# A change to a kernel

A Trainium2 kernel in raw Bass. Each change is traced through the code before it is run; then its result is given, and at the end why.

## The inputs

From the reference program:

~~~python
D_MODEL = 1024
BATCH = 1
SEQ = 1024
DEPTH = 1
CHUNK = 64
D_MIX = D_MODEL
D_A = D_MIX // 2
H_A = 4
C_A = D_A // H_A
MIX_BLOCK = 128
D_B = D_MIX - D_A
HEAD_DIM = 64
H_B = D_B // HEAD_DIM
KV_B = 2
GQA = H_B // KV_B
WINDOW = 128
WIN_CHUNKS = WINDOW // CHUNK
N_BUCKETS = 32
MAX_DISTANCE = 128
IN_WIDTH = 2 * D_A + D_B + 2 * KV_B * HEAD_DIM
D_FF = -(-8 * D_MODEL // (3 * 256)) * 256
EPS = 1e-6
NEG = -1e30
kernel_name = "hybrid_sgu_swa_sink_t5_trunk"
_drawn_inputs = setup_inputs
def setup_inputs(seed: int = 0) -> dict:
    key = jax.random.key(seed)
    ks = jax.random.split(key, 18)
    f32 = jnp.float32
    nrm = lambda k, shape, s: jax.random.normal(k, shape, f32) * s
    return {
        "x": nrm(ks[0], (BATCH, SEQ, D_MODEL), 1.0),
        "mix_norm_g": 1.0 + nrm(ks[1], (DEPTH, D_MODEL), 0.05),
        "w_in": nrm(ks[2], (DEPTH, D_MODEL, IN_WIDTH), D_MODEL ** -0.5),
        "sgu_ln_g": 1.0 + nrm(ks[3], (DEPTH, D_A), 0.05),
        "sgu_ln_b": nrm(ks[4], (DEPTH, D_A), 0.02),
        "sgu_w": nrm(ks[5], (DEPTH, H_A, MIX_BLOCK, MIX_BLOCK), MIX_BLOCK ** -0.5),
        "sgu_b": 1.0 + nrm(ks[6], (DEPTH, H_A, MIX_BLOCK), 0.1),
        "sinks": nrm(ks[7], (DEPTH, H_B), 0.5),
        "rel_bias": nrm(ks[8], (N_BUCKETS, H_B), 0.5),
        "group_norm_g": 1.0 + nrm(ks[9], (DEPTH, D_MIX), 0.05),
        "w_out": nrm(ks[10], (DEPTH, D_MIX, D_MODEL), D_MIX ** -0.5),
        "ffn_norm_g": 1.0 + nrm(ks[11], (DEPTH, D_MODEL), 0.05),
        "w_gate": nrm(ks[12], (DEPTH, D_MODEL, D_FF), D_MODEL ** -0.5),
        "w_up": nrm(ks[13], (DEPTH, D_MODEL, D_FF), D_MODEL ** -0.5),
        "w_down": nrm(ks[14], (DEPTH, D_FF, D_MODEL), D_FF ** -0.5),
        "final_norm_g": 1.0 + nrm(ks[15], (D_MODEL,), 0.05),
    }
def setup_inputs(seed=0):
    import zlib
    import numpy as np
    out = dict(_drawn_inputs(seed))
    spreads = {}
    factors = {'sgu_ln_g': 11.454, 'sgu_ln_b': 27.865, 'sinks': 46.696, 'sgu_b': 3.105}
    for name, (base, spread) in spreads.items():
        noise = np.random.default_rng([zlib.crc32(name.encode()), seed]).standard_normal(out[name].shape)
        drawn = base * np.exp(spread * noise) if base else spread * noise
        out[name] = __import__('jax').numpy.asarray(drawn.astype(out[name].dtype))
    for name, factor in factors.items():
        out[name] = (out[name] * factor).astype(out[name].dtype)
    return out
~~~

## The kernel

This version passes the check below. Parts that the changes do not touch are left out, as marked.

~~~python
import concourse.bass as bass
from concourse import mybir
from contextlib import ExitStack
def bucket_runs(chunk, window, n_buckets, max_distance):
    nb = n_buckets // 2
    exact = nb // 2
    assert max_distance == exact * 2 ** ((nb - exact) // 2)
    def bucket(rel):
        n = abs(rel)
        far = n if n < exact else min(exact + (n * n // (exact * exact)).bit_length() - 1, nb - 1)
        return (nb if rel > 0 else 0) + far
    runs = []
    for at, rel in enumerate(range(1 - window, chunk)):
# ... lines 14 to 18 left out
def hybrid_trunk_layer(nc, x, xT, mix_gT, w_in, sgu_ln_g, sgu_ln_b, sgu_w, sgu_b, sinks, rel_bias,
                       group_norm_g, w_out, ffn_norm_g, w_gate, w_up, w_down, final_norm_g, out):
    F32, F32R = mybir.dt.float32, mybir.dt.float32r
    ALU, ACT, AX = mybir.AluOpType, mybir.ActivationFunctionType, mybir.AxisListType
    P = 128
    ROWS, D = x.shape
    T = ROWS // P
    K = D // P
    DA = sgu_ln_g.shape[0]
    HA = sgu_w.shape[0]
    NBUCK, HB = rel_bias.shape
    DH = (D - DA) // HB
    KV = 2
    G = HB // KV
# ... lines 33 to 39 left out
    EPS, NEG = 1e-6, -1e30
# ... lines 41 to 43 left out
    assert T == 8 and K == 8 and HA == 4 and G == 4 and D == 2 * C and DA == C
    BASE = -(-(nc.sbuf_usable_end - nc.sbuf_bytes_remaining) // 64) * 64
    def at(name, kb, shape, dtype=F32):
        n = 4
        for s in shape[1:]:
            n *= s
        offset = BASE + int(kb * 1024)
        assert offset + n <= nc.sbuf_usable_end, name
        return nc.alloc_sbuf_tensor_at(name, shape, dtype, offset=offset)
# ... lines 53 to 57 left out
    v_sb = [at(f"v_sb{s}", 112 + 2 * s, [P, DA]) for s in range(4)]
# ... lines 59 to 64 left out
    vn = at("vn", 168, [P, T, DA])
    bsB = at("bsB", 188, [P, HA, P])
    sgu_raw = at("sgu_raw", 190, [P, HA, P])
    ya_raw = [at(f"ya_raw{s}", 186 + 2 * s, [P, C]) for s in range(2)]
    roots = [at("roots0", 184, [P, C]), at("roots1", 190, [P, C])]
    kT, vT = at("kT", 192, [P, CH + ROWS]), at("vT", 196.25, [P, CH + ROWS])
    ident = at("ident", 200.5, [P, P])
    small = at("small", 201, [P, 256])
    sgu_wT, Bc = at("sgu_wT", 202, [P, HA, P]), at("Bc", 204, [P, HA, P])
    NV = K + 2 * HA
    vecs, ones = at("vecs", 206, [NV, P]), at("ones", 206.5, [P, P])
    qT = [at("qT0", 168, [P, NCH // 2, G, CH]), at("qT1", 0, [P, NCH // 2, G, CH])]
    V2 = at("V2", 176, [P, NCH, KV, DH])
    bias = at("bias", 188, [P, KV, 2, WIN])
    S = at("S", 8, [P, KV, 2, 2, WIN])
# ... lines 80 to 85 stand in the diff
    woB_raw = [at(f"woB_raw{j}", 144 + 4 * j, [P, D]) for j in range(4)]
    xr = [at(f"xr{s}", a, [P, D]) for s, a in enumerate((160, 164, 26))]
    x2n = at("x2n", 196.25, [P, D])
    ffn_gB = at("ffn_gB", 202, [P, D])
    x2_sq_last = at("x2_sq_last", 16, [P, D])
    QT = HT
    B11 = at("B11", 128, [P, QT, 2, 4, P], F32R)
    B21 = at("B21", 144, [P, QT, 2, 4, P], F32R)
    T14_raw, T14_lo = at("T14_raw", 96, [P, QT, 2, 4, P]), at("T14_lo", 96, [P, QT, 2, 4, P], F32R)
    T23_raw, T23_lo = at("T23_raw", 112, [P, QT, 2, 4, P]), at("T23_lo", 112, [P, QT, 2, 4, P], F32R)
    B22_raw, B22_lo = at("B22_raw", 0, [P, QT, 4, P]), at("B22_lo", 0, [P, QT, 4, P], F32R)
    COMBO_RAW = {"T1": T14_raw[:, :, 0], "T4": T14_raw[:, :, 1], "T2": T23_raw[:, :, 0], "T3": T23_raw[:, :, 1], "B22": B22_raw[:]}
# ... lines 98 to 122 left out
    rb_hi = [at(f"rb_hi{n}", a + 6, [P, C], F32R) for n, a in enumerate(SLOTS_AT)]
    Y = at("Y", 32, [P, T, D])
    fin_g = at("fin_g", 168, [P, D])
    junk = at("junk", 172, [P, D])
    c0 = [0]
    def cols(n):
        c0[0] += n
        assert c0[0] <= 256
        return small[:, c0[0] - n:c0[0]]
    gains = cols(NV)
    grp_g, ln_g, ln_b = gains[:, 0:K], gains[:, K:K + HA], gains[:, K + HA:NV]
# ... lines 134 to 140 stand in the diff
    late = at("late", 207, [P, 64])
    ssq2, ms2, rstd2 = late[:, 0:T], late[:, T:2 * T], late[:, 2 * T:3 * T]
    ssq_f, ms_f, rstd_f = late[:, 3 * T:4 * T], late[:, 4 * T:5 * T], late[:, 5 * T:6 * T]
    ssq_h, ms_h = late[:, 6 * T:6 * T + HT], late[:, 6 * T + HT:7 * T]
    bias_dram = nc.dram_tensor("bias_by_offset", [CH, HB, KW], F32, kind="Internal")
    x2_dram = nc.dram_tensor("x2_rows", [T, P, D], F32, kind="Internal")
    a_dram = {n: nc.dram_tensor(f"act_{n}", [IT, P, C], F32, kind="Internal") for n in ("A11", "A12", "A22", "S1", "S2", "S3", "S4")}
    wT_dram = nc.dram_tensor("w_down_T", [IT, 4, P, C], F32, kind="Internal")
    xt = x.rearrange("(t p) d -> t p d", p=P)
    assert tuple(xT.shape) == (2, K, P, C) and tuple(mix_gT.shape) == (P, K)
    ot = out.rearrange("(t p) d -> t p d", p=P)
# ... lines 152 to 156 left out
    COL = {"k": 2 * DA + HB * DH, "v": 2 * DA + HB * DH + KV * DH}
# ... lines 158 to 160 left out
    UNITS += [(f"q{t}", h) for h in range(2) for t in range(G)]
# ... lines 162 to 201 left out
    with ExitStack() as ctx:
        ps = ctx.enter_context(nc.psum_tensor("ps", [P, 8, C], F32))
        def sem(name):
            return ctx.enter_context(nc.semaphore(name))
        ident_set, ident_ready, consts_ready, zero_ready = (sem(n) for n in ("ident_set", "ident_ready", "consts_ready", "zero_ready"))
        wv0_in, rel_in, setup_in, ffng_in, fin_in = (
            sem(n) for n in ("wv0_in", "rel_in", "setup_in", "ffng_in", "fin_in"))
        bias_out, bias_in, rel_built = sem("bias_out"), sem("bias_in"), sem("rel_built")
        setup_T, gains_ready, wT_copied, wT_ready, rowsum_done, Bc_ready, sinks_ready = (
            sem(n) for n in ("setup_T", "gains_ready", "wT_copied", "wT_ready", "rowsum_done", "Bc_ready", "sinks_ready"))
        x_in = [sem(f"x_in{s}") for s in range(4)]
        x_sq, x_mse, x_rstd, rstd_T, roots_ready, hT_hi_ready, hT_ready = (
            sem(n) for n in ("x_sq", "x_mse", "x_rstd", "rstd_T", "roots_ready", "hT_hi_ready", "hT_ready"))
        block_in = [sem(f"block_in{k}") for k in range(K)]
        LOADED = [16 if k == 0 else 32 for k in range(K)]
        wv_hi_ready, wv_split = sem("wv_hi_ready"), sem("wv_split")
        va_done, v_ready, v_bn, v_stats, v_mse, v_rstd, vn_ready = (
            sem(n) for n in ("va_done", "v_ready", "v_bn", "v_stats", "v_mse", "v_rstd", "vn_ready"))
        raw_in = [sem(f"raw_in{s}") for s in range(2)]
        item_hi, item_split, unit_done, unit_out = (sem(n) for n in ("item_hi", "item_split", "unit_done", "unit_out"))
        mix_done, ya_mixed, u_ready, ya_mul, ya_hi_ready, ya_ready, ya_T, ya_squared, ssqA_ready, msA_ready, rA_ready = (
            sem(n) for n in ("mix_done", "ya_mixed", "u_ready", "ya_mul", "ya_hi_ready", "ya_ready", "ya_T", "ya_squared",
                             "ssqA_ready", "msA_ready", "rA_ready"))
        vwin_T, vwin_ready = sem("vwin_T"), sem("vwin_ready")
# ... lines 226 to 233 stand in the diff
        x2_stored = [sem(f"x2_stored{s}") for s in range(3)]
        out_done, out_added, x2_sq, ms2_ready, rstd2_ready, x2n_ready, h2_T, h2_ready = (
            sem(n) for n in ("out_done", "out_added", "x2_sq", "ms2_ready", "rstd2_ready", "x2n_ready", "h2_T",
                             "h2_ready"))
        A11_in, A12_in, A2_in = ([sem(f"{n}_in{m}") for m in range(2)] for n in ("A11", "A12", "A2"))
        w_hi_ready, w_split, w_summed = sem("w_hi_ready"), sem("w_split"), sem("w_summed")
        T2_raw, T4_raw, combo_raw, combo_hi, combo_ready = (sem(n) for n in ("T2_raw", "T4_raw", "combo_raw", "combo_hi", "combo_ready"))
        prod_done, copied, c_summed, silu_done, a_ready, a_summed = (
            sem(n) for n in ("prod_done", "copied", "c_summed", "silu_done", "a_ready", "a_summed"))
        A11_out = [sem(f"A11_out{n}") for n in range(2)]
        A22_out, A12_S_out = sem("A22_out"), sem("A12_S_out")
        wd_in, wd_summed, wd_out = sem("wd_in"), sem("wd_summed"), sem("wd_out")
        step_in = [sem(f"step_in{n}") for n in range(NSLOT)]
        y_in, step_hi, step_split, step_done, prod_out, y_added = (
            sem(n) for n in ("y_in", "step_hi", "step_split", "step_done", "prod_out", "y_added"))
        half_sq, half_mse = sem("half_sq"), sem("half_mse")
        x2n_half = sem("x2n_half")
        ssq_ready, fin_mse, fin_rstd, fin_ready, stored = (sem(n) for n in ("ssq_ready", "fin_mse", "fin_rstd", "fin_ready", "stored"))
        block = ctx.enter_context(nc.Block())
        @block.sync
        def _(sp):
# ... lines 255 to 262 left out
            def item_load(n):
# ... lines 264 to 269 left out
                else:
                    col = COL[c] if c in COL else (0 if c[0] == "u" else 2 * DA) + int(c[1]) * P
                    if c[0] == "q":
                        src = [w_in_k[:, :, 2 * DA + g * G * DH + int(c[1]) * DH:2 * DA + g * G * DH + (int(c[1]) + 1) * DH] for g in range(KV)]
# ... lines 274 to 278 left out
            for k in range(K):
                sp.dma_start(wv_raw[k // 2][:, k % 2, :], w_in_k[:, k, DA:2 * DA]).then_inc(block_in[k] if k else wv0_in, 16)
# ... lines 281 to 283 left out
            sp.dma_start(vecs[0:HA, :], group_norm_g[0:DA].rearrange("(k p) -> k p", p=P)).then_inc(setup_in, 16)
            sp.dma_start(vecs[HA:K, :].rearrange("t (g d) -> t g d", g=KV),
                         group_norm_g[DA:D].rearrange("(g t d) -> t g d", g=KV, t=G)).then_inc(setup_in, 16)
# ... lines 287 to 318 left out
            for t in range(G):
                for g in range(KV):
                    row = DA + (g * G + t) * DH
# ... lines 322 to 343 left out
            for r in range(T):
# ... lines 345 to 354 left out
                if r == 5:
# ... lines 356 to 360 left out
                    sp.wait_ge(pv_done, T)
# ... lines 362 to 481 left out
        def _(pool):
            nc.gpsimd.memset(ident[:], 0.0).then_inc(ident_set, 1)
            nc.gpsimd.memset(minus_half, -0.5).then_inc(consts_ready, 1)
            pool.wait_ge(ident_set, 1)
            nc.gpsimd.affine_select(out=ident[:], in_=ident[:], compare_op=ALU.not_equal, fill=1.0, base=0,
                                    pattern=[[-1, P]], channel_multiplier=1).then_inc(ident_ready, 1)
            def root(src, ms, dst, n, mse, done, value):
                nc.gpsimd.tensor_scalar(ms, src, 1.0 / n, EPS, ALU.mult, ALU.add).then_inc(mse, 1)
                pool.wait_ge(mse, value)
                nc.gpsimd.tensor_tensor(dst, ms, minus_half[:, 0:dst.shape[1]], ALU.pow).then_inc(done, 1)
            def x_roots(h):
                cs = slice(HT * h, HT * h + HT)
                pool.wait_ge(x_sq, HT * h + HT)
                root(ssq_x[:, cs], ms_x[:, cs], rstd_x[:, cs], D, x_mse, x_rstd, h + 1)
            def v_root(r):
                pool.wait_ge(v_stats, r + 1)
                nc.gpsimd.tensor_scalar(ms_v[:, r:r + 1], mv_v[:, 2 * r + 1:2 * r + 2], EPS, None, ALU.add).then_inc(v_mse, 1)
                pool.wait_ge(v_mse, r + 1)
                nc.gpsimd.tensor_tensor(rstd_v[:, r:r + 1], ms_v[:, r:r + 1], minus_half[:, 0:1], ALU.pow).then_inc(v_rstd, 1)
            pool.wait_ge(consts_ready, 1)
            nc.gpsimd.memset(ones[:], 1.0).then_inc(zero_ready, 1)
# ... lines 503 to 518 left out
            root(ssqA, msA, rA, DA, msA_ready, rA_ready, 1)
            def w_sum(i, n, m):
                sub = nc.gpsimd.tensor_tensor
                if n == "S1":
# ... lines 523 to 525 left out
                    sub(w_r["P5", m][:], A21s[m][:], A22s[m][:], ALU.add).then_inc(w_summed, 1)
# ... lines 527 to 530 left out
                    else:
                        pool.wait_ge(A12_in[m], 32)
                    pool.wait_ge(w_summed, summed_at(i, "S1", m))
                    sub(w_r["P6", m][:], w_r["P5", m][:], (w_r["P1", m] if i else A11x[m])[:], ALU.subtract).then_inc(w_summed, 1)
                elif n == "S3":
                    if i:
                        pool.wait_ge(prod_done, done_at(i - 1, "P7", m))
                    sub(w_r["P7", m][:], (w_r["P1", m] if i else A11x[m])[:], A21s[m][:], ALU.subtract).then_inc(w_summed, 1)
                else:
                    pool.wait_ge(A12_in[m], 16 * (i + 2))
                    if i:
                        pool.wait_ge(prod_done, done_at(i - 1, "P3", m))
# ... lines 543 to 550 stand in the diff
                        w_sum(0, n, m)
# ... lines 552 to 557 stand in the diff
                n = 4 * q
                pool.wait_ge(wd_in, 32 * (q + 1))
                for d, x, y in ((1, 1, 0), (3, 3, 1), (2, 2, 3), (0, 3, 0)):
                    nc.gpsimd.tensor_tensor(wd[:, d, :], wd[:, x, :], wd[:, y, :], ALU.subtract).then_inc(wd_summed, 1)
                    n += 1
                    pool.wait_ge(wd_summed, n)
            def a_sums(i):
                pool.wait_ge(a_ready, 4 * i + 3)
                if i:
                    pool.wait_ge(A12_S_out, 80 * i)
                nc.gpsimd.tensor_tensor(Q1[:], U2[:], U5[:], ALU.add).then_inc(a_summed, 1)
                if i:
# ... lines 570 to 579 left out
            root(ssq2[:, T - 1:T], ms2[:, T - 1:T], rstd2[:, T - 1:T], D, ms2_ready, rstd2_ready, T)
# ... lines 581 to 596 left out
            for r in range(HT):
                pool.wait_ge(ssq_ready, r + 1)
                root(ssq_f[:, r:r + 1], ms_f[:, r:r + 1], rstd_f[:, r:r + 1], D, fin_mse, fin_rstd, r + 1)
            pool.wait_ge(half_sq, HT)
            nc.gpsimd.tensor_scalar(ms_h, ssq_h, 1.0 / D, EPS, ALU.mult, ALU.add).then_inc(half_mse, 1)
            pool.wait_ge(half_mse, 1)
            for r in range(HT, T):
                pool.wait_ge(ssq_ready, r + 1)
                nc.gpsimd.tensor_scalar(ms_f[:, r:r + 1], ssq_f[:, r:r + 1], 1.0 / D, ms_h[:, r - HT:r - HT + 1], ALU.mult, ALU.add).then_inc(fin_mse, 1)
                pool.wait_ge(fin_mse, r + 1)
                nc.gpsimd.tensor_tensor(rstd_f[:, r:r + 1], ms_f[:, r:r + 1], minus_half[:, 0:1], ALU.pow).then_inc(fin_rstd, 1)
        @block.tensor
        def _(pe):
            mm = nc.tensor.matmul
            def split_mm(dst, lhs, rhs, start, stop, onto=False):
                mm(dst, lhs[0], rhs[0], start=start, stop=False, skip_group_check=onto)
                mm(dst, lhs[0], rhs[1], start=False, stop=False, skip_group_check=onto)
                return mm(dst, lhs[1], rhs[0], start=False, stop=stop, skip_group_check=onto)
# ... lines 615 to 623 left out
            def roots_T(h):
                pe.wait_ge(x_rstd, h + 1)
                pe.wait_ge(v_ready, HT * h + 3 + h)
                for t in range(HT):
                    r = HT * h + t
                    last = nc.tensor.transpose(ps[:, ROOT_BANK[h], t * P:(t + 1) * P], rstd_x[:, r:r + 1].to_broadcast([P, P]), ident[:])
                last.then_inc(rstd_T, 1)
            pe.wait_ge(ident_ready, 1)
            for n in range(WARM):
                nc.tensor.transpose(ps[:, 0, 0:P], ident[:], ident[:])
            pe.wait_ge(hT_hi_ready, 1)
            pe.wait_ge(wv_hi_ready, 1)
            for t in range(HT):
                mm(ps[:, t, :], hT_hi[0][:, 0, t * P:(t + 1) * P], wv_hi[:, 0], start=True, stop=False)
            pe.wait_ge(wv_split, 1)
            for t in range(HT):
                mm(ps[:, t, :], hT_hi[0][:, 0, t * P:(t + 1) * P], wv_lo[:, 0], start=False, stop=False)
            pe.wait_ge(hT_ready, 1)
            for t in range(HT):
                mm(ps[:, t, :], hT_lo[0][:, 0, t * P:(t + 1) * P], wv_hi[:, 0], start=False, stop=False)
            for k in range(1, K):
                gate_block(0, k)
                if k == 5:
                    pe.wait_ge(setup_in, 112)
                    for h in range(HA):
                        last = nc.tensor.transpose(ps[:, 5, h * P:(h + 1) * P], sgu_raw[:, h, :], ident[:])
                    last.then_inc(setup_T, 1)
                    nc.tensor.transpose(ps[:, 4, 0:NV], vecs[:], ident[0:NV, 0:NV]).then_inc(setup_T, 1)
            pe.wait_ge(gains_ready, 1)
            pe.wait_ge(wT_copied, 1)
            for k in range(K):
                gate_block(1, k)
                if k == 4:
# ... lines 657 to 659 left out
                    mm(ps[:, 3, :], ones[:], sgu_wT[:].rearrange("q h p -> q (h p)"), start=True, stop=True).then_inc(rowsum_done, 1)
# ... lines 661 to 672 left out
            def spatial(m):
# ... lines 674 to 679 left out
                for t in range(HT):
                    last = mm(ps[:, MIX_BANK[m % 2], t * P:(t + 1) * P], vn[:, HT * half + t, h * P:(h + 1) * P], sgu_wT[:, h, :], start=True, stop=True)
                last.then_inc(mix_done, 1)
            def ya_rows(m):
# ... lines 684 to 686 left out
                for t in range(HT):
                    last = nc.tensor.transpose(ps[:, 4 + m % 2, t * P:(t + 1) * P], ya_raw[m % 2][:, t * P:(t + 1) * P], ident[:])
                last.then_inc(ya_T, 1)
            def value_windows(w):
# ... lines 691 to 694 left out
                for c in range(4):
                    a = (4 * w + c) * CH
                    last = nc.tensor.transpose(ps[:, 3 + w, c * P:(c + 1) * P], vT[:, a:a + WIN], ident[:])
# ... lines 698 to 716 left out
            def logits(r):
# ... lines 718 to 724 left out
                for ci in range(2):
                    c = 2 * r + ci
                    for tp in range(2):
                        for g in range(KV):
                            rows = slice(g * DH, (g + 1) * DH)
                            q = qT[r // HT][rows, c % (NCH // 2), 2 * tp:2 * tp + 2, :].rearrange("p t q -> p (t q)")
                            last = mm(ps[:, 3 + g, (2 * ci + tp) * P:(2 * ci + tp + 1) * P], q, kT[rows, c * CH:c * CH + WIN],
                                      start=True, stop=True)
                last.then_inc(logits_done, 1)
            def probs_T(r, ci):
                pe.wait_ge(pn_ready, r + 1)
                if ci == 1:
                    pe.wait_ge(pT_ready, 2 * r + 1)
                for g in range(KV):
                    for tp in range(2):
                        last = nc.tensor.transpose(ps[:, 5, (2 * g + tp) * P:(2 * g + tp + 1) * P], S[:, g, ci, tp, :], ident[:])
                last.then_inc(p_T, 1)
# ... lines 742 to 758 stand in the diff
            unit(NQ1 + 2)
            probs_T(0, 0)
            unit(NQ1 + 3)
            probs_T(0, 1)
            logits(1)
            values(0)
            def out_unit(r, n):
                u = out_at(r, n) - 1
                h = n % 2
                if u >= 3:
                    pe.wait_ge(out_added, u - 2)
                elif u < 2:
                    pe.wait_ge(unit_out, NU - 1 + u)
                if n < 2:
                    lhs = [ya[:, r, hl] for hl in range(2)]
                    rhs = (woA_hi, woA_lo)
                else:
                    pe.wait_ge(yb_ready, r + 1)
                    lhs = [yb[r % 2][:, hl] for hl in range(2)]
                    rhs = (woB_hi, woB_lo)
                cs = slice(h * C, (h + 1) * C)
                for k in range(4):
                    if n == 2 and r == 0:
                        pe.wait_ge(woB_split, k + 1)
                    last = split_mm(ps[:, u % 3, :], (lhs[0][:, k, :], lhs[1][:, k, :]), (rhs[0][:, k, cs], rhs[1][:, k, cs]), k == 0, k == 3)
                last.then_inc(out_done, 1)
            def h2_transposed(r, kh):
                if r == T - 1 and kh == 0:
                    pe.wait_ge(x2n_half, 1)
                else:
                    pe.wait_ge(x2n_ready, r + 1)
                if r == T - 2 and kh:
                    pe.wait_ge(out_added, out_at(T - 2, 3))
                elif r == T - 1:
                    pe.wait_ge(out_added, out_at(T - 1, 2 + kh))
                elif r or kh:
                    pe.wait_ge(h2_ready, 2 * r + kh)
                for k in range(4):
                    a = (4 * kh + k) * P
# ... lines 798 to 815 stand in the diff
                    if 0 < r < T - 2:
                        h2_transposed(r - 1, 0)
                    out_unit(r + 1, 1)
                    if r == T - 2:
                        h2_transposed(r - 1, 0)
                    values(r + 1)
                    if 0 < r < T - 2:
                        h2_transposed(r - 1, 1)
# ... lines 824 to 832 stand in the diff
                    if p in ("P1", "P2"):
                        pe.wait_ge(h2_ready, 2 * HT)
                    else:
                        pe.wait_ge(combo_ready, HT + ("P6", "P5", "P7", "P3", "P4").index(p))
                if p == "P1":
                    if i >= 2 and m == 0:
                        pe.wait_ge(silu_done, 4 * (i - 2) + 4)
                    if i >= 2 and m == 1:
                        pe.wait_ge(a_ready, 4 * (i - 2) + 4)
                    if i == 0 and m == 0:
                        pe.wait_ge(s_added, 2 * T + 1)
                    if i == 1:
                        pe.wait_ge(h2_ready, 2 * T)
                elif p == "P2":
                    if i:
                        pe.wait_ge(c_summed, 6 * (i - 1) + 1 + m)
# ... lines 849 to 855 stand in the diff
                    if i:
                        pe.wait_ge(c_summed, 6 * (i - 1) + 5 + m)
                    else:
                        pe.wait_ge(h2_ready, 2 * T)
                elif p == "P7":
                    pe.wait_ge(copied, 6 * i + 3 + m)
                elif p == "P3":
                    pe.wait_ge(copied, 6 * i + 5 + m)
                else:
                    pe.wait_ge(c_summed, 6 * i + 3 + m)
                dst = ps[:, bank(i, p, m), :].rearrange("p (t n) -> p t n", n=P)
# ... lines 867 to 907 left out
        def _(act_e):
            actv = nc.scalar.activation
            def square(r):
                act_e.wait_ge(x_in[r % 4], 16 * (r // 4 + 1))
                actv(xs[r % 4][:], xs[r % 4][:], ACT.Square, accum_out=ssq_x[:, r:r + 1]).then_inc(x_sq, 1)
            def xT_block(h, k):
                act_e.wait_ge(block_in[k], LOADED[k] + 16 * h)
                actv(hT_hi[h][:, k, :], hT_raw[h][:, k, :], ACT.Copy).then_inc(hT_hi_ready, 1)
            def wv_block(k):
# ... lines 917 to 920 left out
                actv(wv_hi[:, k, :], wv_raw[k // 2][:, k % 2, :], ACT.Copy, scale=mix_g[:, k:k + 1]).then_inc(wv_hi_ready, 1)
            def gated_rows(r):
# ... lines 923 to 926 left out
                actv(v_sb[r % 4][:], ps[:, r, :], ACT.Gelu_apprx_tanh, scale=rstd_x[:, r:r + 1]).then_inc(v_ready, 1)
            ARRIVED = [0, 0]
            def item(c):
# ... lines 930 to 932 left out
                if c[0] == "A":
# ... lines 934 to 937 left out
                    actv(woA_hi[:, m, :], raw[n % 2][:], ACT.Copy, scale=grp_g[:, m:m + 1]).then_inc(item_hi, 1)
                else:
# ... lines 940 to 943 left out
                    for k in range(K):
                        last = actv(w_hi[SLOT[c]][:, k, :], raw[n % 2][:, k * P:(k + 1) * P], ACT.Copy, scale=mix_g[:, k:k + 1])
# ... lines 946 to 966 left out
            def roots_copy(h):
# ... lines 968 to 970 left out
                actv(roots[h][:], ps[:, ROOT_BANK[h], :], ACT.Copy).then_inc(roots_ready, 1)
# ... lines 972 to 975 left out
            def u_gelu(m):
                act_e.wait_ge(unit_out, NU0 + m + 1)
                u = ps[:, (NU0 + m) % 2, :]
                actv(u, u, ACT.Gelu_apprx_tanh).then_inc(u_ready, 1)
            def ya_hi_rows(m):
# ... lines 981 to 984 left out
                actv(ya[:, HT * half:HT * half + HT, 0, h, :], ya_raw[m % 2][:].rearrange("p (t n) -> p t n", n=P), ACT.Copy).then_inc(ya_hi_ready, 1)
            def ya_square(m):
                h, half = m // 2, m % 2
                act_e.wait_ge(ya_T, m + 1)
                for t in range(HT):
                    part, r = ps[:, 4 + m % 2, t * P:(t + 1) * P], HT * half + t
                    last = actv(part, part, ACT.Square, accum_out=ssq_ya[:, h * T + r:h * T + r + 1])
# ... lines 992 to 1004 left out
            def probabilities(r):
                act_e.wait_ge(negm_ready, r + 1)
                for g in range(KV):
                    for ci in range(2):
                        for tp in range(2):
                            n = 4 * g + 2 * ci + tp
                            last = actv(S[:, g, ci, tp, :], S[:, g, ci, tp, :], ACT.Exp, bias=neg_m[:, n:n + 1], accum_out=den[:, n:n + 1])
                    if g == 0:
                        yield
                last.then_inc(p_ready, 1)
                act_e.wait_ge(sinkd_ready, r + 1)
                actv(sink_e, sink_d, ACT.Exp).then_inc(sinke_ready, 1)
                yield
            def probs_to_sbuf(r, ci):
                act_e.wait_ge(p_T, 2 * r + ci + 1)
                if r:
                    act_e.wait_ge(pv_done, r)
                actv(pT[:, ci, :], ps[:, 5, :], ACT.Copy).then_inc(pT_ready, 1)
# ... lines 1023 to 1029 stand in the diff
                act_e.wait_ge(ybraw_ready, r + 1)
                if r >= 2:
# ... lines 1032 to 1039 stand in the diff
                    act_e.wait_ge(unit_done, NU)
                actv(woB_hi[:, t, :], woB_raw[t][:], ACT.Copy, scale=grp_g[:, HA + t:HA + t + 1]).then_inc(woB_hi_ready, 1)
            def x2_square(r):
                act_e.wait_ge(out_added, out_at(r, 3))
                if r and r < T - 1:
                    act_e.wait_ge(h2_T, 2 * r)
                actv((x2n if r < T - 1 else x2_sq_last)[:], xr[r % 3][:], ACT.Square, accum_out=ssq2[:, r:r + 1]).then_inc(x2_sq, 1)
            def h2_split(r, kh):
                flat = "p k n -> p (k n)"
                act_e.wait_ge(h2_T, 2 * r + kh + 1)
                src = ps[:, H2_BANK[r, kh], :]
                if r < HT:
                    actv((B11, B21)[kh][:, r, 0].rearrange(flat), src, ACT.Copy)
                    actv(T14_raw[:, r, kh].rearrange(flat), src, ACT.Copy).then_inc(combo_raw, 1)
                else:
                    dst = B22_raw[:, r - HT] if kh else T23_raw[:, r - HT, 1]
                    actv(dst.rearrange(flat), src, ACT.Copy).then_inc(combo_raw, 1)
            def T2_hi(t):
                act_e.wait_ge(T2_raw, t + 1)
                if t == 0:
                    act_e.wait_ge(pv_done, T)
                    act_e.wait_ge(p_T, 2 * T)
                actv(COMBO_HI["T2"][:, t].rearrange("p k n -> p (k n)"), T23_raw[:, t, 0].rearrange("p k n -> p (k n)"), ACT.Copy).then_inc(combo_hi, 1)
            def combo_to_hi(n):
                act_e.wait_ge(out_done, 4 * T)
                act_e.wait_ge(h2_ready, 2 * T - 2 if n == "T1" else 2 * T)
                actv(COMBO_HI[n].rearrange("p t k n -> p t (k n)"), COMBO_RAW[n].rearrange("p t k n -> p t (k n)"), ACT.Copy).then_inc(combo_hi, 1)
            def weight_hi(i, p, m):
# ... lines 1068 to 1082 left out
                actv(w_h[p, m][:], src[:], ACT.Copy).then_inc(w_hi_ready, 1)
# ... lines 1084 to 1127 left out
            def copy_product(i, n):
                p, m = (("P1", 0), ("P1", 1), ("P6", 0), ("P6", 1), ("P5", 0), ("P5", 1))[n]
                act_e.wait_ge(prod_done, done_at(i, p, m))
                if i == 0 and n == 0:
                    act_e.wait_ge(out_done, 4 * T)
                if n == 0:
                    dst = G1
                    if i:
                        act_e.wait_ge(a_ready, 4 * i - 3)
                elif n == 1:
                    dst = U1[i % 2]
                    if i >= 2:
# ... lines 1140 to 1146 stand in the diff
                        act_e.wait_ge(a_ready, 4 * i - 1)
                elif n == 3:
                    dst = U2
                    if i:
                        act_e.wait_ge(A12_S_out, 80 * i)
                elif n == 4:
                    dst = G5
                    if i:
                        act_e.wait_ge(a_ready, 4 * i)
                else:
                    dst = U5
# ... lines 1158 to 1162 left out
                actv(dst[:], ps[:, bank(i, p, m), :], ACT.Copy).then_inc(copied, 1)
            def gate_silu(i, n):
                if n < 3:
                    g = (G1, G5, G2)[n]
                    act_e.wait_ge(c_summed, 6 * i + 2 * n + 1)
                    actv(g[:], g[:], ACT.Silu).then_inc(silu_done, 1)
                else:
                    act_e.wait_ge(prod_done, done_at(i, "P4", 0))
                    act_e.wait_ge(a_ready, 4 * i + 2)
                    actv(G5[:], ps[:, bank(i, "P4", 0), :], ACT.Silu).then_inc(silu_done, 1)
            def step_to_hi(s):
                n = s % NSLOT
                act_e.wait_ge(step_in[n], 32 * (s // NSLOT + 1))
                actv(ra_hi[n][:], ra[n][:], ACT.Copy).then_inc(step_hi, 1)
                actv(rb_hi[n][:], rb[n][:], ACT.Copy).then_inc(step_hi, 1)
# ... lines 1178 to 1235 left out
            def row_square(r):
                if r < HT:
# ... lines 1238 to 1241 left out
                    actv(junk[:], Y[:, r, :], ACT.Square, accum_out=ssq_f[:, r:r + 1]).then_inc(ssq_ready, 1)
                else:
                    act_e.wait_ge(y_added, HT * (len(PR) - 1) + r - HT + 1)
                    act_e.wait_ge(ssq_ready, r)
                    actv(junk[:, 0:C], Y[:, r, 0:C], ACT.Square, accum_out=ssq_f[:, r:r + 1]).then_inc(ssq_ready, 1)
            for s in range(4, NSTEP):
                step_to_hi(s)
            for r in range(HT, T):
# ... lines 1250 to 1255 left out
                actv(junk[:, C:D], Y[:, r, C:D], ACT.Square, accum_out=ssq_h[:, r - HT:r - HT + 1]).then_inc(half_sq, 1)
# ... lines 1257 to 1259 left out
        def _(dve):
            tt, ts, stt = nc.vector.tensor_tensor, nc.vector.tensor_scalar, nc.vector.scalar_tensor_tensor
# ... lines 1262 to 1265 left out
            def wv_block(k):
                dve.wait_ge(wv_hi_ready, k + 1)
                stt(wv_lo[:, k, :], wv_raw[k // 2][:, k % 2, :], mix_g[:, k:k + 1], wv_hi[:, k, :].bitcast(F32), ALU.mult, ALU.subtract).then_inc(wv_split, 1)
# ... lines 1269 to 1275 left out
            def v_centre(r):
                dve.wait_ge(v_rstd, r + 1)
                ts(vn[:, r, :], v_sb[r % 4][:], mv_v[:, 2 * r:2 * r + 1], rstd_v[:, r:r + 1], ALU.subtract, ALU.mult).then_inc(vn_ready, 1)
            def item(c):
                n = ITEMS.index(c)
                dve.wait_ge(item_hi, n + 1)
                if c[0] == "A":
                    m = int(c[1])
                    stt(woA_lo[:, m, :], raw[n % 2][:], grp_g[:, m:m + 1], woA_hi[:, m, :].bitcast(F32), ALU.mult, ALU.subtract).then_inc(item_split, 1)
                else:
                    s = SLOT[c]
                    for k in range(K):
                        last = stt(w_lo[s][:, k, :], raw[n % 2][:, k * P:(k + 1) * P], mix_g[:, k:k + 1], w_hi[s][:, k, :].bitcast(F32), ALU.mult, ALU.subtract)
# ... lines 1289 to 1295 left out
            def offsets():
# ... lines 1297 to 1299 left out
                for h in range(HA):
                    last = stt(Bc[:, h, :], ps[:, 3, h * P:(h + 1) * P], ln_b[:, h:h + 1], bsB[:, h, :], ALU.mult, ALU.add)
                last.then_inc(Bc_ready, 1)
                for ci in range(2):
                    for t2 in range(2):
                        rows = slice(t2 * CH, (t2 + 1) * CH)
                        last = ts(neg_sink[rows].rearrange("p (g c a) -> p g c a", g=KV, c=2)[:, :, ci, :],
                                  sinks_rep[rows].rearrange("p (g a b) -> p g a b", g=KV, a=2)[:, :, :, t2], -1.0, None, ALU.mult)
# ... lines 1308 to 1330 left out
            def evict(j):
# ... lines 1332 to 1334 left out
                src, root = ps[:, j % 2, :], roots[half][:]
                rows = slice(CH + half * C, CH + (half + 1) * C)
                if c == "k":
                    if half == 0:
                        dve.wait_ge(zero_ready, 3)
                    last = tt(kT[:, rows], src, root, ALU.mult)
                elif c == "v":
                    last = tt(vT[:, rows], src, root, ALU.mult)
                elif c[0] == "u":
                    last = tt(src, src, root, ALU.mult)
                else:
                    chunks = "p (c q) -> p c q"
                    last = stt(qT[half][:, :, int(c[1]), :], src.rearrange(chunks, q=CH), SCALE, root.rearrange(chunks, q=CH), ALU.mult, ALU.mult)
                last.then_inc(unit_out, 1)
            def ya_mix(m):
# ... lines 1350 to 1356 left out
                stt(ya_raw[m % 2][:].rearrange("p (t n) -> p t n", n=P), ps[:, MIX_BANK[m % 2], :].rearrange("p (t n) -> p t n", n=P), ln_g[:, h:h + 1],
                    Bc[:, h, :].unsqueeze(1).to_broadcast([P, HT, P]), ALU.mult, ALU.add).then_inc(ya_mixed, 1)
            def ya_gate(m):
                dve.wait_ge(ya_mixed, m + 1)
                dve.wait_ge(u_ready, m + 1)
                tt(ya_raw[m % 2][:], ya_raw[m % 2][:], ps[:, (NU0 + m) % 2, :], ALU.mult).then_inc(ya_mul, 1)
# ... lines 1363 to 1389 left out
            nc.vector.tensor_reduce(ssqA, ssq_ya.rearrange("p (h t) -> p t h", h=HA), AX.X, ALU.add).then_inc(ssqA_ready, 1)
# ... lines 1391 to 1396 left out
            def add_bias(r):
# ... lines 1398 to 1400 left out
                else:
                    dve.wait_ge(p_T, 2 * r)
                dve.wait_ge(logits_done, r + 1)
                for g in range(KV):
                    last = tt(S[:, g].rearrange("p c a j -> p c (a j)"), ps[:, 3 + g, :].rearrange("p (c n) -> p c n", c=2),
                              bias[:, g].rearrange("p a j -> p (a j)").unsqueeze(1).to_broadcast([P, 2, 2 * WIN]), ALU.add)
# ... lines 1407 to 1413 left out
            def maxima(r):
                nc.vector.tensor_reduce(smax, S[:].rearrange("p g c a j -> p (g c a) j"), AX.X, ALU.max).then_inc(s_max, 1)
                dve.wait_ge(s_max, r + 1)
                stt(neg_m, smax, -1.0, neg_sink, ALU.mult, ALU.min).then_inc(negm_ready, 1)
                dve.wait_ge(negm_ready, r + 1)
                tt(sink_d, neg_m, neg_sink, ALU.subtract).then_inc(sinkd_ready, 1)
            def normal_probs(r):
                dve.wait_ge(p_ready, r + 1)
                dve.wait_ge(sinke_ready, r + 1)
                tt(den_all, den, sink_e, ALU.add).then_inc(den_ready, 1)
                dve.wait_ge(den_ready, r + 1)
                nc.vector.reciprocal(rden, den_all).then_inc(rden_ready, 1)
                dve.wait_ge(rden_ready, r + 1)
                flat = S[:].rearrange("p g c a j -> p (g c a) j")
                tt(flat, flat, rden.unsqueeze(2).to_broadcast([P, HB, WIN]), ALU.mult).then_inc(pn_ready, 1)
# ... lines 1429 to 1434 stand in the diff
            def add_out(r, n):
                u, h = out_at(r, n) - 1, n % 2
                cs = slice(h * C, (h + 1) * C)
                dve.wait_ge(out_done, u + 1)
                if n == 0:
                    dve.wait_ge(xr_in[r % 3], 16 * (r // 3 + 1))
                    if r == 0:
                        dve.wait_ge(rA_ready, 1)
                if n == 2:
                    dve.wait_ge(rB_ready, r + 1)
                    dve.wait_ge(out_added, out_at(r, 1))
                scale = (rA if n < 2 else rB)[:, r:r + 1]
                stt(xr[r % 3][:, cs], ps[:, u % 3, :], scale, xr[r % 3][:, cs], ALU.mult, ALU.add).then_inc(out_added, 1)
            def norm_x2(r):
# ... lines 1449 to 1453 left out
                if r == T - 1:
                    stt(x2n[:, 0:C], xr[r % 3][:, 0:C], rstd2[:, r:r + 1], ffn_gB[:, 0:C], ALU.mult, ALU.mult).then_inc(x2n_half, 1)
                    stt(x2n[:, C:D], xr[r % 3][:, C:D], rstd2[:, r:r + 1], ffn_gB[:, C:D], ALU.mult, ALU.mult).then_inc(x2n_ready, 1)
                    return
                stt(x2n[:], xr[r % 3][:], rstd2[:, r:r + 1], ffn_gB[:], ALU.mult, ALU.mult).then_inc(x2n_ready, 1)
# ... lines 1459 to 1500 left out
                    dve.wait_ge(w_summed, summed_at(i, "S4", m))
                src = A22s[m] if p == "P4" else w_r[p, m]
                tt(w_l[p, m][:], src[:], w_h[p, m][:].bitcast(F32), ALU.subtract).then_inc(w_split, 1)
            add_bias(0)
            maxima(0)
            evict(NQ1 + 1)
            normal_probs(0)
            evict(NQ1 + 2)
            evict(NQ1 + 3)
            add_bias(1)
            maxima(1)
# ... lines 1512 to 1517 stand in the diff
            woB_piece(1)
            for r in range(T):
                if r:
                    norm_x2(r - 1)
                if r and r + 1 < T:
                    add_out(r + 1, 0)
                if r + 2 < T:
                    add_bias(r + 2)
                    maxima(r + 2)
                if r == 0:
                    woB_piece(2)
                    woB_piece(3)
# ... lines 1530 to 1543 stand in the diff
                if r == T - 3:
                    weight_lo(0, "P1", 0)
                    weight_lo(0, "P1", 1)
            weight_lo(0, "P2", 0)
            weight_lo(0, "P6", 0)
            norm_x2(T - 1)
            h2_lo(T - 2, 0)
            h2_lo(T - 2, 1)
            weight_lo(0, "P2", 1)
            def sum_product(i, n):
                g, m = n // 2, n % 2
                dst = ((G1, U1[i % 2]), (G5, U5), (G2, U2))[g][m]
# ... lines 1556 to 1558 left out
                tt(dst[:], ps[:, bank(i, p, m), :], dst[:], ALU.add).then_inc(c_summed, 1)
            def gate(i, n):
                dve.wait_ge(silu_done, 4 * i + n + 1)
                if n < 3:
                    u = (U1[i % 2], U5, U2)[n]
                    dve.wait_ge(c_summed, 6 * i + 2 * n + 2)
                    tt(u[:], (G1, G5, G2)[n][:], u[:], ALU.mult).then_inc(a_ready, 1)
                else:
# ... lines 1567 to 1572 left out
                    tt(U4[:], ps[:, bank(i, "P4", 1), :], G5[:], ALU.mult).then_inc(a_ready, 1)
# ... lines 1574 to 1640 left out
            def add_product(q, n):
# ... lines 1642 to 1654 left out
                tt(Y[:, r0 + n, cs], ps[:, DOWN_BANK[p][n], :], Y[:, r0 + n, cs], ALU.add).then_inc(y_added, 1)
            def final(r):
                dve.wait_ge(fin_rstd, r + 1)
                for cs in STORES[r]:
                    stt(Y[:, r, cs], Y[:, r, cs], rstd_f[:, r:r + 1], fin_g[:, cs], ALU.mult, ALU.mult).then_inc(fin_ready, 1)
# ... lines 1660 to 1696 left out
~~~

## The check

Each version is built for the chip and then run in the instruction-level simulator with its race detector on. The run must end, and the outputs must be finite and agree with the reference within bounds. A version can fail by a data race, a semaphore race, a deadlock, NaN or inf, wrong values, a read of memory that it has not written, or a refusal by the build. The simulator fills memory that was never written with NaN and refuses most reads of bytes that still belong to an earlier tile.

## Change 1, to the kernel above

~~~diff
--- before.py
+++ after.py
@@ -80,6 +80,7 @@
     pT = at("pT", 12, [P, 2, C])
     yb = [at(f"yb{s}", 16 + 4 * s, [P, 2, G, P], F32R) for s in range(2)]
     yb_raw = at("yb_raw", 24, [P, G, P])
+    yb_sq = at("yb_sq", 206, [P, P])
     ya = at("ya", 96, [P, T, 2, HA, P], F32R)
     woA_hi, woA_lo = at("woA_hi", 64, [P, HA, D], F32R), at("woA_lo", 80, [P, HA, D], F32R)
     woB_hi, woB_lo = at("woB_hi", 32, [P, G, D], F32R), at("woB_lo", 48, [P, G, D], F32R)
@@ -134,7 +135,7 @@
     ssq_x, ms_x, rstd_x = cols(T), cols(T), cols(T)
     st_v, mv_v, ms_v, rstd_v = cols(6), cols(2 * T), cols(T), cols(T)
     ssq_ya, ssqA, msA, rA = cols(HA * T), cols(T), cols(T), cols(T)
-    ssqB, msB, rB = cols(T), cols(T), cols(T)
+    msB, rB = cols(T), cols(T)
     sinks_rep, neg_sink = cols(HB), cols(HB)
     smax, neg_m, sink_d, den, sink_e, den_all, rden = (cols(HB) for _ in range(7))
     minus_half, mix_g = cols(T), cols(K)
@@ -226,8 +227,8 @@
         logits_done, s_added, s_max, negm_ready, sinkd_ready, p_ready, sinke_ready, den_ready, rden_ready, pn_ready = (
             sem(n) for n in ("logits_done", "s_added", "s_max", "negm_ready", "sinkd_ready", "p_ready", "sinke_ready",
                              "den_ready", "rden_ready", "pn_ready"))
-        p_T, pT_ready, pv_done, ybraw_ready, yb_hi_ready, yb_ready, yb_T, yb_squared, msB_ready, rB_ready = (
-            sem(n) for n in ("p_T", "pT_ready", "pv_done", "ybraw_ready", "yb_hi_ready", "yb_ready", "yb_T", "yb_squared",
+        p_T, pT_ready, pv_done, ybraw_ready, yb_hi_ready, yb_ready, yb_squared, yb_summed, yb_total, msB_ready, rB_ready = (
+            sem(n) for n in ("p_T", "pT_ready", "pv_done", "ybraw_ready", "yb_hi_ready", "yb_ready", "yb_squared", "yb_summed", "yb_total",
                              "msB_ready", "rB_ready"))
         woB_hi_ready, woB_split = sem("woB_hi_ready"), sem("woB_split")
         xr_in = [sem(f"xr_in{s}") for s in range(3)]
@@ -543,8 +544,6 @@
                     pool.wait_ge(w_summed, summed_at(i, "S2", m))
                     sub(w_r["P3", m][:], w_r["P2", m][:], w_r["P6", m][:], ALU.subtract).then_inc(w_summed, 1)
             for r in range(T):
-                pool.wait_ge(yb_squared, r + 1)
-                root(ssqB[:, r:r + 1], msB[:, r:r + 1], rB[:, r:r + 1], DA, msB_ready, rB_ready, r + 1)
                 if r == T - 1:
                     pool.wait_ge(out_done, out_at(T - 1, 1))
                     for n, m in SUMS[0][:2]:
@@ -552,6 +551,8 @@
                 if r >= 1:
                     pool.wait_ge(x2_sq, r)
                     root(ssq2[:, r - 1:r], ms2[:, r - 1:r], rstd2[:, r - 1:r], D, ms2_ready, rstd2_ready, r)
+                pool.wait_ge(msB_ready, r + 1)
+                nc.gpsimd.tensor_tensor(rB[:, r:r + 1], msB[:, r:r + 1], minus_half[:, 0:1], ALU.pow).then_inc(rB_ready, 1)
             for n, m in SUMS[0][2:5]:
                 w_sum(0, n, m)
             def wd_sums(q):
@@ -742,17 +743,15 @@
             def values(r):
                 pe.wait_ge(pT_ready, 2 * r + 2)
                 if r:
-                    pe.wait_ge(yb_squared, r)
+                    pe.wait_ge(msB_ready, r)
                 for ci in range(2):
                     for g in range(KV):
                         last = mm(ps[g * DH:(g + 1) * DH, 6, ci * G * CH:(ci + 1) * G * CH], V2[:, 2 * r + ci, g, :], pT[:, ci, g * G * CH:(g + 1) * G * CH],
                                   start=True, stop=True)
                 last.then_inc(pv_done, 1)
-            def yb_rows(r):
-                pe.wait_ge(ybraw_ready, r + 1)
-                for t in range(G):
-                    last = nc.tensor.transpose(ps[:, 6, t * P:(t + 1) * P], yb_raw[:, t, :], ident[:])
-                last.then_inc(yb_T, 1)
+            def yb_totals(r):
+                pe.wait_ge(yb_summed, r + 1)
+                mm(ps[:, 6, 0:1], yb_sq[:], ones[:, 0:1], start=True, stop=True).then_inc(yb_total, 1)
             unit(NQ1)
             logits(0)
             unit(NQ1 + 1)
@@ -798,18 +797,18 @@
                     last = nc.tensor.transpose(ps[:, H2_BANK[r, kh], k * P:(k + 1) * P], x2n[:, a:a + P], ident[:])
                 last.then_inc(h2_T, 1)
             out_unit(0, 0)
-            yb_rows(0)
             out_unit(0, 1)
             out_unit(1, 0)
             probs_T(1, 0)
+            yb_totals(0)
             logits(2)
             probs_T(1, 1)
             for r in range(T):
                 if 0 < r < T - 1:
-                    yb_rows(r)
                     probs_T(r + 1, 0)
                     out_unit(r + 1, 0)
                     probs_T(r + 1, 1)
+                    yb_totals(r)
                 if 0 < r < T - 2:
                     logits(r + 2)
                 if r + 1 < T:
@@ -824,9 +823,9 @@
                 out_unit(r, 2)
                 if r == T - 2:
                     h2_transposed(r - 1, 1)
+                out_unit(r, 3)
                 if r == T - 2:
-                    yb_rows(r + 1)
-                out_unit(r, 3)
+                    yb_totals(r + 1)
             def product(i, p, m):
                 pe.wait_ge(w_split, split_at(i, p, m))
                 if i == 0:
@@ -849,7 +848,7 @@
                     elif m == 0:
                         pe.wait_ge(pT_ready, 2 * T)
                     else:
-                        pe.wait_ge(yb_squared, T)
+                        pe.wait_ge(msB_ready, T)
                 elif p == "P6":
                     pe.wait_ge(copied, 6 * i + 1 + m)
                 elif p == "P5":
@@ -1023,7 +1022,6 @@
             def yb_to_sbuf(r):
                 act_e.wait_ge(pv_done, r + 1)
                 if r:
-                    act_e.wait_ge(yb_T, r)
                     act_e.wait_ge(yb_ready, r)
                 actv(yb_raw[:].rearrange("p t (c q) -> p t c q", c=2), ps[:, 6, :].rearrange("p (c t q) -> p t c q", c=2, t=G),
                      ACT.Copy).then_inc(ybraw_ready, 1)
@@ -1032,8 +1030,7 @@
                     act_e.wait_ge(out_done, out_at(r - 2, 3))
                 actv(yb[r % 2][:, 0], yb_raw[:], ACT.Copy).then_inc(yb_hi_ready, 1)
             def yb_square(r):
-                act_e.wait_ge(yb_T, r + 1)
-                actv(ps[:, 6, :], ps[:, 6, :], ACT.Square, accum_out=ssqB[:, r:r + 1]).then_inc(yb_squared, 1)
+                actv(ps[:, 6, :], ps[:, 6, :], ACT.Square).then_inc(yb_squared, 1)
             def woB_piece(t):
                 act_e.wait_ge(block_in[t], LOADED[t] + 48)
                 if t == 0:
@@ -1140,7 +1137,7 @@
                         act_e.wait_ge(A11_out[i % 2], 16 * (i // 2))
                         act_e.wait_ge(a_summed, 4 * (i - 2) + 3)
                     if i == 1:
-                        act_e.wait_ge(yb_T, T)
+                        act_e.wait_ge(yb_ready, T)
                 elif n == 2:
                     dst = G2
                     if i:
@@ -1429,6 +1426,15 @@
             def yb_lo(r):
                 dve.wait_ge(yb_hi_ready, r + 1)
                 tt(yb[r % 2][:, 1], yb_raw[:], yb[r % 2][:, 0].bitcast(F32), ALU.subtract).then_inc(yb_ready, 1)
+            def yb_sum(r):
+                dve.wait_ge(yb_squared, r + 1)
+                if r:
+                    dve.wait_ge(yb_total, r)
+                tensor = ps[:, 6, :].rearrange("p (c t q) -> p c q t", c=2, t=G)
+                nc.vector.tensor_reduce(yb_sq[:].rearrange("p (c q) -> p c q", c=2), tensor, AX.X, ALU.add).then_inc(yb_summed, 1)
+            def yb_mean(r):
+                dve.wait_ge(yb_total, r + 1)
+                ts(msB[:, r:r + 1], ps[:, 6, 0:1], 1.0 / DA, EPS, ALU.mult, ALU.add).then_inc(msB_ready, 1)
             def woB_piece(t):
                 dve.wait_ge(woB_hi_ready, t + 1)
                 stt(woB_lo[:, t, :], woB_raw[t][:], grp_g[:, HA + t:HA + t + 1], woB_hi[:, t, :].bitcast(F32), ALU.mult, ALU.subtract).then_inc(woB_split, 1)
@@ -1512,6 +1518,7 @@
             yb_lo(0)
             add_out(0, 0)
             normal_probs(1)
+            yb_sum(0)
             add_out(0, 1)
             add_out(1, 0)
             woB_piece(0)
@@ -1530,14 +1537,20 @@
                 if r + 1 < T:
                     if r:
                         h2_lo(r - 1, 0)
+                    if r + 2 < T or r == 0:
+                        yb_mean(r)
                     add_out(r + 1, 1)
                     yb_lo(r + 1)
+                if r + 2 >= T and r:
+                    yb_mean(r)
                 add_out(r, 2)
                 if r + 2 < T:
                     normal_probs(r + 2)
                 if r and r + 1 < T:
                     h2_lo(r - 1, 1)
                 add_out(r, 3)
+                if r + 1 < T:
+                    yb_sum(r + 1)
                 if r == T - 2:
                     T2_to_lo(0)
                     T2_to_lo(1)
~~~

### Trace

1. Hunks in order.
- Layout: adds `yb_sq` at 206 KiB, [P, P] F32, 512 bytes.
- Columns: drops `ssqB` (8 columns), so later names in `small` move down.
- Semaphores: `yb_T` goes; `yb_summed` and `yb_total` arrive.
- Pool: the B root is removed. `rB` is now a `pow` of `msB` after `msB_ready`, placed after the `ssq2` root.
- PE definitions: `values` waits on `msB_ready`; `yb_rows` becomes `yb_totals`, a one-column matmul into bank 6.
- PE schedule: `yb_totals(0)` follows `probs_T(1, 0)`, `yb_totals(r)` follows `probs_T(r + 1, 1)`, and `yb_totals(T - 1)` follows `out_unit(T - 2, 3)`.
- PE product P2: waits `msB_ready` T.
- ACT: `yb_to_sbuf` loses its `yb_T` wait; `yb_square` loses its wait and its accumulator; `copy_product` waits `yb_ready` T.
- DVE: new `yb_sum` and `yb_mean`, and their places in the schedule.

2. Do the bytes of `yb_sq` collide? It covers 206 to 206.5 KiB. `ffn_gB` ends at 206, `ones` starts at 206.5, and `late` starts at 207. `vecs` shares the bytes. Its reader is the PE transpose at k == 5, which increments `setup_T`. The first `yb_sum` waits on `yb_squared`, which follows `pv_done` from a much later PE matmul. PE matmuls complete in program order, so that use of `vecs` is finished. The `small` total shrinks, so its assertion closes.

3. Is the new sum the same quantity? `values` writes bank 6 at partition g*64+d and column c*256+t*64+q. `rearrange("p (c t q) -> p c q t")` puts t innermost, and the reduction leaves [p, c, q] with 128 columns. `mm(ps[:, 6, 0:1], yb_sq[:], ones[:, 0:1], ...)` sums over the 128 partitions and puts row c*64+q on its partition. That is the sum over g, d and t for each row, and `1.0 / DA, EPS` turns it into the mean plus epsilon. The value is right. The operands are fp32 in SBUF, the output is fp32 in one PSUM bank, and the reduction has one PSUM input. These are legal placements.

4. Is bank 6 ordered within a row? `yb_to_sbuf` waits `pv_done`, then copies. `yb_square` comes later on the ACT queue, behind `yb_to_sbuf`'s own wait for `ybraw_ready` r+1, which covers the copy, and overwrites the bank in place. Its call sites are left out, so its place relative to other ACT work cannot be read. `yb_sum` waits `yb_squared` r+1, `yb_totals` waits `yb_summed` r+1, `yb_mean` waits `yb_total` r+1, and `values(r + 1)` waits `msB_ready` r+1. Each handover is a semaphore on the producing instruction, so no two engines meet in the bank. `yb_sq` is rewritten by `yb_sum(r)` only after `yb_total` r, which closes that reuse.

5. Is `yb_raw` overwritten too early? `yb_to_sbuf(r)` waits `yb_ready` r, after DVE's `yb_lo(r - 1)` read it. ACT's own read in the hi copy precedes it, because `yb_lo` waited `yb_hi_ready`. PE no longer reads `yb_raw`. This closes.

6. Pool at r = 7: the order is now `out_done` wait, two `w_sum`, `ssq2` root for row 6, then `rB` for row 7. Could this order stall? DVE already needs `norm_x2(6)`, hence that root, before `add_out(7, 2)`. The `rB` step adds only `msB_ready` 8. No pool cycle appears.

7. Do the first trips run? DVE: `normal_probs(1)`, `yb_sum(0)`, `add_out(0, 1)`. PE: `probs_T(1, 0)` needs `pn_ready` 2, which precedes `yb_sum(0)`; then `yb_totals(0)` needs `yb_summed` 1. In DVE trip r = 0, `yb_mean(0)` comes before `yb_lo(1)`. PE `values(1)` waits `msB_ready` 1, which `yb_mean(0)` supplies. Then `pv_done` 2, `ybraw_ready` 2, `yb_hi_ready` 2, and `yb_lo(1)` passes.

8. Middle trip r = 3: `r + 2 < T` holds, so DVE runs `h2_lo(2, 0)`, `yb_mean(3)`, `add_out(4, 1)`, `yb_lo(4)`. PE runs `yb_totals(3)` before `logits(5)` and `values(4)`. `yb_summed` 4 was produced by `yb_sum(3)` at the end of DVE trip 2. `values(4)` waits `msB_ready` 4, given by `yb_mean(3)`. The order is sound.

9. Trip r = 6 = T-2: does `yb_mean(6)` still come before `yb_lo(7)`? `if r + 2 < T or r == 0:` reads 8 < 8, false, and r is not 0, so the early call is skipped. `r + 1 < T` holds, so DVE goes on to `add_out(7, 1)` and `yb_lo(7)`. Only after that block does `if r + 2 >= T and r: yb_mean(r)` issue `yb_mean(6)`.
- `yb_lo(7)` executes `dve.wait_ge(yb_hi_ready, 8)`.
- The eighth `yb_hi_ready` comes from the ACT copy guarded by `act_e.wait_ge(ybraw_ready, r + 1)`, that is 8.
- The eighth `ybraw_ready` comes from `yb_to_sbuf(7)`, guarded by `act_e.wait_ge(pv_done, r + 1)`, that is 8.
- `pv_done` rises once per `values` call. `values(0)` and `values(r + 1)` for r = 0 to 6 make 8, so the eighth is `values(7)` in PE trip 6.
- `values(7)` executes `pe.wait_ge(msB_ready, 7)`.

10. Who supplies `msB_ready` 7? The pool's root on `msB` is gone, so only `yb_mean` increments it. Trips 0 to 5 give 6, and the seventh is `yb_mean(6)`, queued on DVE behind `yb_lo(7)`. DVE waits for ACT, ACT for PE, and PE for DVE. The cycle has no timing in it and does not depend on the omitted ACT schedule, since its guards are printed inside the functions.

11. Remaining place, r = 7: `yb_totals(7)` after `out_unit(6, 3)` and `yb_mean(7)` before `add_out(7, 2)` would be consistent, with `yb_sum(7)` at the end of DVE trip 6. That trip never ends. `copy_product`'s wait for `yb_ready` 8 and P2's wait for `msB_ready` 8 are never met either.

12. Weighing: the arithmetic, the bytes and the bank handovers hold, and rows 0 to 5 should pass through the new chain. The certain fault is the cycle in trip 6: `yb_lo(7)` ahead of `yb_mean(6)`, while `values(7)` needs `msB_ready` 7. No race is found ahead of it in the printed lines. The forecast is a run that stops with DVE, ACT and PE waiting on each other.

Verdict before the run: it deadlocks (chance of passing: 2 in 100).

### Result

The version deadlocked.

~~~text
DeadlockException: Deadlock detected!
simulate(): machine quiescent with 24 timeline(s) still parked — deadlock:
  Core 0: PE waits for DVE, DVE waits for ACT, ACT waits for PE.
  Core 0: PE is stuck at I-3428 (Matmult, kernel.py:749): msB_ready (Sem185) is 6 and must be >= 7. DVE I-8857 (TensorScalarPtr, kernel.py:1437) would add 1, but comes 1 instruction after I-8855, where DVE is stuck; 1 more instruction would add to it.
  Core 0: DVE is stuck at I-8855 (TensorTensor, kernel.py:1428): yb_hi_ready (Sem180) is 7 and must be >= 8. ACT I-7225 (Activation, kernel.py:1031) would add 1, but comes 3 instructions after I-7221, where ACT is stuck.
  Core 0: ACT is stuck at I-7221 (EventSemaphore, just before kernel.py:1026): pv_done (Sem17
~~~

## Trying a fix

Steps 9 and 10 found this cycle. The message's `msB_ready` 6 against 7 is PE in `values(7)`, `yb_hi_ready` 7 against 8 is DVE in `yb_lo(7)`, and ACT stands at `pv_done`, where the text is cut. `yb_mean(6)` must precede `yb_lo(7)`; only row 7 belongs later.

~~~diff
--- before.py
+++ after.py
@@ -1538,9 +1538,8 @@
                     if r:
                         h2_lo(r - 1, 0)
-                    if r + 2 < T or r == 0:
-                        yb_mean(r)
+                    yb_mean(r)
                     add_out(r + 1, 1)
                     yb_lo(r + 1)
-                if r + 2 >= T and r:
+                if r + 1 == T:
                     yb_mean(r)
                 add_out(r, 2)
~~~

Each row still gets one `yb_mean`: rows 0 to 6 before `yb_lo(r + 1)`, row 7 before `add_out(7, 2)`, so `msB_ready` still reaches 8. `yb_totals(6)` precedes `values(7)` on PE, and its `yb_summed` 7 comes from DVE trip 5. The risk is the tail: `yb_sum(7)` needs `yb_squared` 8, whose place on ACT is left out. Its likely place after `yb_to_sbuf(7)` makes a pass probable. Chance of passing: 88 in 100.

The patched version passed the check.

The run confirms that the fault was the place of `yb_mean(6)` and that the tail after it ends; the patched version was not run on a chip. The patch cures the cycle, since each wait on it now has its increment ahead. It keeps the whole change; `add_out(7, 1)` now queues behind `yb_total` 7, as in earlier rows. A call between `add_out(r + 1, 1)` and `yb_lo(r + 1)` would also break the cycle. The forecast's place of `yb_square(7)` rested on left-out lines.

## Why change 1 failed

The rule is that an increment must not be queued behind a wait that depends on it. It follows from the in-order streams in the code. Before the change `values` waited for `yb_squared`, raised by ACT after PE's `yb_rows`, so no DVE step stood between a row's square and the next `values`. By the code a chip would hang too, whatever the timing; the chip was not run.

The trace in hindsight. The forecast was right. Step 9 decided it, by evaluating the guard at r = 6 and following `yb_lo(7)` to `values(7)`; step 10 closed the cycle. Both steps hold.

The ACT call sites are left out. Step 10 does not need them, because the guards are printed inside the functions. Step 4 leaves open where `yb_square` sits in that queue. The pass of the patched version bears out, in the simulator, what steps 2 to 5 say of `yb_sq`'s bytes, the sum's layout, the bank 6 handovers and `yb_raw`, and the row 7 order of steps 6 and 11.

To carry over. When a wait in one engine's loop moves to a semaphore raised by another engine's new step, evaluate each guard on that step at every trip where its value changes, the last two here included. Check that the increment is queued ahead of any wait that depends on the waiter.
